# A change to a kernel

A Trainium2 kernel in raw Bass. Each change is traced through the code before it is run; then its result is given, and at the end why.

## The inputs

From the reference program:

~~~python
D_MODEL = 1024
BATCH = 1
SEQ = 256
DEPTH = 1
N_MIXERS = 3
N_HEADS = 16
HEAD_DIM = D_MODEL // N_HEADS
D_FF = 4 * D_MODEL
NORM_EPS = 1e-6
REL_BUCKETS = 32
REL_MAX_DIST = 128
MOBA_BLOCK = 256
MOBA_TOPK = 3
MOBA_Q_CHUNK = 16
A_IN_COLS = 3 * N_HEADS * HEAD_DIM
SWA_WINDOW = 128
SWA_BLOCK = 128
SWA_KV_HEADS = 2
SWA_GROUP = N_HEADS // SWA_KV_HEADS
B_IN_COLS = (N_HEADS + 2 * SWA_KV_HEADS) * HEAD_DIM
DSA_KV_RANK = D_MODEL // 4
DSA_IDX_HEADS = 8
DSA_IDX_DIM = 64
DSA_TOPK_MAX = 256
DSA_Q_CHUNK = 128
C_SPLITS = [N_HEADS * HEAD_DIM, DSA_KV_RANK, DSA_IDX_HEADS * DSA_IDX_DIM, DSA_IDX_DIM, DSA_IDX_HEADS]
C_IN_COLS = sum(C_SPLITS)
N_A = len(range(0, DEPTH, N_MIXERS))
N_B = len(range(1, DEPTH, N_MIXERS))
N_C = len(range(2, DEPTH, N_MIXERS))
kernel_name = "hybrid_moba_swa_dsa_trunk"
_drawn_inputs = setup_inputs
def setup_inputs(seed: int = 0) -> dict:
    key = jax.random.key(seed)
    ks = jax.random.split(key, 20)
    nrm = lambda k, shape, fan_in: jax.random.normal(k, shape, jnp.float32) * fan_in ** -0.5
    gain = lambda k, shape: 1.0 + 0.02 * jax.random.normal(k, shape, jnp.float32)
    D, HD = D_MODEL, N_HEADS * HEAD_DIM
    return {
        "x": jax.random.normal(ks[0], (BATCH, SEQ, D), jnp.float32),
        "rel_bias": 0.5 * jax.random.normal(ks[1], (REL_BUCKETS, N_HEADS), jnp.float32),
        "norm_mix": gain(ks[2], (DEPTH, D)),
        "norm_mlp": gain(ks[3], (DEPTH, D)),
        "mlp_up": nrm(ks[4], (DEPTH, D, D_FF), D),
        "mlp_down": nrm(ks[5], (DEPTH, D_FF, D), D_FF),
        "a_w_in": nrm(ks[6], (N_A, D, A_IN_COLS), D),
        "a_w_out": nrm(ks[7], (N_A, HD, D), HD),
        "b_w_in": nrm(ks[8], (N_B, D, B_IN_COLS), D),
        "b_sinks": 0.5 * jax.random.normal(ks[9], (N_B, N_HEADS), jnp.float32),
        "b_w_out": nrm(ks[10], (N_B, HD, D), HD),
        "c_w_in": nrm(ks[11], (N_C, D, C_IN_COLS), D),
        "c_kv_norm": gain(ks[12], (N_C, DSA_KV_RANK)),
        "c_w_uk": nrm(ks[13], (N_C, DSA_KV_RANK, N_HEADS, HEAD_DIM), DSA_KV_RANK),
        "c_w_uv": nrm(ks[14], (N_C, DSA_KV_RANK, N_HEADS, HEAD_DIM), DSA_KV_RANK),
        "c_w_out": nrm(ks[15], (N_C, HD, D), HD),
        "final_norm": gain(ks[16], (D,)),
    }
def setup_inputs(seed=0):
    import zlib
    import numpy as np
    out = dict(_drawn_inputs(seed))
    spreads = {}
    factors = {'norm_mix': 7.759, 'norm_mlp': 10.056, 'final_norm': 8.176}
    for name, (base, spread) in spreads.items():
        noise = np.random.default_rng([zlib.crc32(name.encode()), seed]).standard_normal(out[name].shape)
        drawn = base * np.exp(spread * noise) if base else spread * noise
        out[name] = __import__('jax').numpy.asarray(drawn.astype(out[name].dtype))
    for name, factor in factors.items():
        out[name] = (out[name] * factor).astype(out[name].dtype)
    return out
~~~

## The kernel

This version passes the check below. Parts that the changes do not touch are left out, as marked.

~~~python
from contextlib import ExitStack
import numpy as np
import concourse.bass as bass
from concourse import mybir
F32 = mybir.dt.float32
F32R = mybir.dt.float32r
ALU = mybir.AluOpType
ACT = mybir.ActivationFunctionType
P = 128
D = 1024
T = 256
TB = T // P
KB = D // P
HEADS = 16
DH = D // HEADS
PAIRS = HEADS // 2
F = 4 * D
CW = 256
CHUNKS_IN = D // CW
CHUNKS_OUT = D // CW
CHUNKS_UP = F // CW
CE = D * CW // P
HALF = CE // 2
SLOTS = 4
OUT0 = 3 * CHUNKS_IN
MLP0 = OUT0 + CHUNKS_OUT
WHOLE_MIX = 3
WHOLE = 1
SPLIT0 = 2 * (MLP0 - WHOLE)
PIECES = 4
FILL = 3
YT_FIRST = 5
ROOT = 1.0 / 32
assert ROOT * ROOT * D == 1.0
IN_PARTS = [(0, "v"), (0, "q"), (0, "k")] + [(c, part) for c in range(1, CHUNKS_IN) for part in "qkv"]
PART_BASE = {"q": 0, "k": D, "v": 2 * D}
BUCKETS = 32
MAX_DIST = 128
BV = P + T
EPS = 1e-6
MASKED = 3.0e38
SCALE = DH ** -0.5
HI, LO = 0, 1
def shape_constants():
    n = T - 1 - np.arange(T)
    exact = BUCKETS // 2
    large = exact + (np.log(np.maximum(n, 1) / exact) / np.log(MAX_DIST / exact) * (BUCKETS - exact)).astype(np.int64)
    bucket = np.where(n < exact, n, np.minimum(large, BUCKETS - 1))
    return {"bucket_onehot": (np.arange(BUCKETS)[:, None] == bucket[None, :]).astype(np.float32)}
def build(nc, x, rel_bias, norm_mix, norm_mlp, mlp_up, mlp_down, w_in, w_out, final_norm,
          bucket_onehot, out):
    x_rows = x[0].rearrange("(b p) d -> b p d", p=P)
    out_rows = out[0].rearrange("(b p) d -> b p d", p=P)
    w_in_v = w_in[0].rearrange("(k p) n -> p k n", p=P)
    w_out_v = w_out[0].rearrange("(k p) n -> p k n", p=P)
    up_v = mlp_up[0].rearrange("(k p) n -> p k n", p=P)
    down_v = mlp_down[0].rearrange("(k p) n -> p k n", p=P)
    bias_dram = nc.dram_tensor("bias_by_distance", [HEADS, BV], F32, kind="Internal").ap()
    with ExitStack() as ctx:
        def sb(name, shape, dt=F32):
            return ctx.enter_context(nc.sbuf_tensor(name, shape, dt))
        def sem(name):
            return ctx.enter_context(nc.semaphore(name))
        h_sb = sb("h_sb", [P, TB, D])
        y_sb = sb("y_sb", [P, TB, D])
        yT = sb("yT", [P, KB, 2, T], F32R)
        raw = sb("raw", [P, SLOTS, CE])
# ... lines 68 to 81 left out
        hT = sb("hT", [P, 2, 2, 2, T], F32R)
        gain = sb("gain", [P, D])
        squares = sb("squares", [P, 2, 512])
        mix_rows = sb("mix_rows", [KB, P])
# ... lines 86 to 92 left out
        rinv = sb("rinv", [P, 4, TB])
        stat = sb("stat", [P, 6, 6])
        SS0, SS1, SS2, PART_VAR, SD, RSTD = range(6)
        MEAN, INV, INV_ROOT = SS2, RSTD, SD
        bank = [ctx.enter_context(nc.psum_tensor(f"bank{i}", [P, 512], F32)) for i in range(8)]
        UNIT = [0, 1]
        FIRST_UNIT = {"q": [0, 1], "k": [4, 5]}
        SCORE = [2, 3, 4, 5]
        VALUES = [6, 7]
        MIX = 2
        BIAS = 3
        IDLE = 7
        ACC = [[0, 1], [2, 3]]
        UP = [4, 5]
        NORM = [[4, 5], [6, 7]]
        SPREAD = [4, 5]
        FIRST = [[4, 4, 6, 6, 5, 5, 5, 5], [6, 6, 6, 6, 7, 7, 7, 7]]
        raw_full = [sem(f"raw_full{i}") for i in range(SLOTS)]
        x_half = [sem(f"x_half{i}") for i in range(2)]
        x_next = sem("x_next")
        ident_made, tables_loaded = sem("ident_made"), sem("tables_loaded")
        mix_loaded, mix_turned, mix_ready = sem("mix_loaded"), sem("mix_turned"), sem("mix_ready")
        gain_next, bias_loaded = sem("gain_next"), sem("bias_loaded")
        bias_summed, bias_vec, bias_stored = sem("bias_summed"), sem("bias_vec"), sem("bias_stored")
        v_piece = [sem(f"v_piece{i}") for i in range(PIECES - 1)]
        q_first, fill_made, yf_done = sem("q_first"), sem("fill_made"), sem("yf_done")
        warm_made, sd_done = sem("warm_made"), sem("sd_done")
        square0_act, eps_made = sem("square0_act"), sem("eps_made")
        spread_done, yn_done, ylo0_pool = sem("spread_done"), sem("yn_done"), sem("ylo0_pool")
        hi_done, lo_done = sem("hi_done"), sem("lo_done")
        ss_early, ss_late, var_done = sem("ss_early"), sem("ss_late"), sem("var_done")
        gained, factor_done, inv_scaled = sem("gained"), sem("factor_done"), sem("inv_scaled")
        rstd_done, y_done = sem("rstd_done"), sem("y_done")
        yt_done, yhi_done, ylo_done = sem("yt_done"), sem("yhi_done"), sem("ylo_done")
        unit_done, v_ready, part_done, qk_ready = sem("unit_done"), sem("v_ready"), sem("part_done"), sem("qk_ready")
        scores_done, biased, exp_done = sem("scores_done"), sem("biased"), sem("exp_done")
        rinv_done, normed = sem("rinv_done"), sem("normed")
        pt_done, pt_ready = sem("pt_done"), sem("pt_ready")
        pv_done, othi_done, ot_ready = sem("pv_done"), sem("othi_done"), sem("ot_ready")
        mix_done, wout_used, h_done = sem("mix_done"), sem("wout_used"), sem("h_done")
        up_done, upart_done, z_done = sem("up_done"), sem("upart_done"), sem("z_done")
        s_done, hhi_done, hT_ready = sem("s_done"), sem("hhi_done"), sem("hT_ready")
        down_done, mlp_done, seeded = sem("down_done"), sem("mlp_done"), sem("seeded")
        mean_part, mean_done, inv_done = sem("mean_part"), sem("mean_done"), sem("inv_done")
        left_ready, right_ready, stored = sem("left_ready"), sem("right_ready"), sem("stored")
        block = ctx.enter_context(nc.Block())
        def cols(slot_tensor, slot):
            return slot_tensor[:, slot, :].rearrange("p (k n) -> p k n", k=KB)
        def rows(slot_tensor, slot):
            return slot_tensor[:, slot, :].rearrange("p (k n) -> p k n", k=2)
        def yN(ks, tb):
            return y_sb[:, tb, :].rearrange("p (k n) -> p k n", k=KB)[:, ks, :]
        def unit_of(c, part):
            return 2 * IN_PARTS.index((c, part))
        def unit_bank(c, part, i):
            return bank[FIRST_UNIT[part][i] if c == 0 else UNIT[i]]
        @block.sync
        def _(sp):
            def load(slot, src, split):
                if split is not None:
                    sp.wait_ge(lo_done, split)
                n = CE // src.shape[1]
                nc.sync.dma_start(raw[:, slot, :].rearrange("p (k n) -> p k n", n=n), src
                                  ).then_inc(raw_full[slot], 16)
            for b in range(2):
                own = slice(b * 512, (b + 1) * 512)
                nc.sync.dma_start(h_sb[:, 0, own], x_rows[0][:, own]).then_inc(x_half[b], 16)
            for i in range(PIECES):
                if i == 2:
                    nc.sync.dma_start(h_sb[:, 1, :], x_rows[1]).then_inc(x_next, 16)
                ks = slice(i * KB // PIECES, (i + 1) * KB // PIECES)
                nc.sync.dma_start(cols(raw, 0)[:, ks, :], w_in_v[:, ks, 2 * D:2 * D + CW]
                                  ).then_inc(v_piece[i] if i < PIECES - 1 else raw_full[0], 16)
            nc.sync.dma_start(cols(raw, 1)[:, 0:4, :], w_in_v[:, 0:4, 0:CW]).then_inc(q_first, 16)
            nc.sync.dma_start(cols(raw, 1)[:, 4:8, :], w_in_v[:, 4:8, 0:CW]).then_inc(raw_full[1], 16)
            for t, (c, part) in enumerate(IN_PARTS):
                if t > WHOLE:
                    own = slice(PART_BASE[part] + c * CW, PART_BASE[part] + (c + 1) * CW)
                    if t == SLOTS:
                        sp.wait_ge(unit_done, TB)
                    load(t % SLOTS, w_in_v[:, :, own], 2 * (t - SLOTS - WHOLE) + 2 if t > SLOTS else None)
            for q in range(CHUNKS_OUT):
                load(q, w_out_v[:, 2 * q:2 * q + 2, :], 2 * (OUT0 + q - SLOTS - WHOLE) + 2)
            with sp.Fori(0, CHUNKS_UP // 2) as i:
                for r in range(2):
                    load(2 * r, up_v[:, :, bass.ds(i * 2 * CW + r * CW, CW)], 8 * i + SPLIT0 - 6 + 4 * r)
                    load(2 * r + 1, down_v[:, bass.ds(i * 4 + 2 * r, 2), :], 8 * i + SPLIT0 - 4 + 4 * r)
            sp.wait_ge(left_ready, 1)
            nc.sync.dma_start(out_rows[0][:, 0:512], y_sb[:, 0, 0:512]).then_inc(stored, 16)
            for tb in range(TB):
                sp.wait_ge(right_ready, tb + 1)
                nc.sync.dma_start(out_rows[tb][:, 512:D], y_sb[:, tb, 512:D]).then_inc(stored, 16)
            sp.wait_ge(stored, 16 * 2 * TB)
            sp.wait_ge(bias_stored, 16)
        @block.gpsimd
        def _(pool):
            pool.wait_ge(warm_made, 1)
            nc.gpsimd.affine_select(ident[:], warm[:, 0:P], [[-1, P]], ALU.is_equal, 0.0, base=0,
                                    channel_multiplier=1).then_inc(ident_made, 1)
            nc.gpsimd.memset(bv_sb[:, T:BV], MASKED).then_inc(fill_made, 1)
            pool.wait_ge(fill_made, 1)
            pool.wait_ge(bias_vec, 1)
            nc.gpsimd.dma_start(bias_dram, bv_sb[:]).then_inc(bias_stored, 16)
            for b in range(2):
                pool.wait_ge(yhi_done, b + 1)
                ks, tok = slice(4 * b, 4 * b + 4), slice(0, P)
                nc.gpsimd.tensor_tensor(yT[:, ks, LO, tok], yN(ks, 0), yT[:, ks, HI, tok].bitcast(F32),
                                        ALU.subtract).then_inc(ylo0_pool, 1)
            pool.wait_ge(bias_stored, 16)
            pool.wait_ge(raw_full[2], 16)
            def tiles(a):
                src = bass.AP(tensor=bias_dram.tensor, offset=bias_dram.offset + a * (4 * BV),
                              ap=[[1, P], [BV, 4], [1, T]])
                nc.gpsimd.dma_start(bias_sb[:], src).then_inc(bias_loaded, 16)
            tiles(0)
            for a in range(1, CHUNKS_IN):
                pool.wait_ge(biased, 4 * a)
                tiles(a)
                if a == 2:
                    nc.gpsimd.dma_start(gain[:], norm_mlp.partition_broadcast(P).rearrange("p a d -> p (a d)")
                                        ).then_inc(gain_next, 16)
            pool.wait_ge(y_done, 2 * TB)
            nc.gpsimd.dma_start(gain[:], final_norm.partition_broadcast(P)).then_inc(gain_next, 16)
        @block.tensor
        def _(pe):
            mm = nc.tensor.matmul
            def transposes_first(tb):
                for k in range(KB):
                    if tb == 0 and k == 4:
                        pe.wait_ge(mix_loaded, 16)
                        nc.tensor.transpose(bank[MIX][:, 0:KB], mix_rows[:], ident[0:KB, 0:KB]).then_inc(mix_turned, 1)
                    if tb == 0 and k % 4 == 0:
                        pe.wait_ge(x_half[k // 4], 16)
                    if tb == 1 and k == 0:
                        pe.wait_ge(x_next, 16)
                    last = nc.tensor.transpose(bank[FIRST[tb][k]][:, k % 4 * P:(k % 4 + 1) * P],
# ... lines 229 to 231 left out
            def spread_factor(tb):
                pe.wait_ge(rstd_done, tb + 1)
                per_row = stat[:, tb, RSTD:RSTD + 1]
                same = bass.AP(tensor=per_row.tensor, offset=per_row.offset, ap=[per_row.ap[0], [0, P]])
                mm(bank[SPREAD[tb]][:, 0:P], same, ident[:], start=True, stop=True).then_inc(spread_done, 1)
            def transposes(tb, b):
                pe.wait_ge(y_done, 2 * tb + b + 1)
                for k in range(4):
                    last = nc.tensor.transpose(bank[NORM[tb][b]][:, k * P:(k + 1) * P],
                                               y_sb[:, tb, (4 * b + k) * P:(4 * b + k + 1) * P], ident[:])
                last.then_inc(yt_done, 1)
            def unit_free(n):
                if n < 2:
                    return
                c, part = (0, "q") if IN_PARTS[n // 2] == (1, "q") else IN_PARTS[n // 2 - 1]
                if part == "v":
                    pe.wait_ge(v_ready, 2 * c + n % 2 + 1)
                else:
                    pe.wait_ge(qk_ready, 4 * c + 2 * (part == "k") + n % 2 + 1)
            def v_first(tb):
                acc = bank[UNIT[tb]][:, 0:CW]
                wf = cols(raw, 0)
                for k in range(KB):
                    if k == 3 and tb == 0:
                        spread_factor(0)
                    if k == 4 and tb == 0:
                        transposes_first(1)
                    if k == 0 and tb == 1:
                        spread_factor(1)
                    if k in ((0, 2, 4) if tb == 0 else (0, 4)):
                        pe.wait_ge(yf_done, k // 2 + 1 if tb == 0 else k // 4 + 4)
                    if tb == 0 and k % (KB // PIECES) == 0:
                        i = k // (KB // PIECES)
                        pe.wait_ge(v_piece[i] if i < PIECES - 1 else raw_full[0], 16)
                    last = mm(acc, yF[:, k, tb * P:(tb + 1) * P], wf[:, k, :], start=(k == 0), stop=(k == KB - 1))
                last.then_inc(unit_done, 1)
            def v_unit(c, tb):
# ... lines 269 to 273 left out
                acc = bank[UNIT[tb]][:, 0:CW]
                tok = slice(tb * P, (tb + 1) * P)
                for k in range(KB):
                    mm(acc, yT[:, k, HI, tok], wh[:, k, :], start=(k == 0), stop=False)
# ... lines 278 to 280 left out
            def qk_unit(c, part, i):
                n = unit_of(c, part)
                pe.wait_ge(lo_done, n + 2 - 2 * WHOLE)
                unit_free(n + i)
                wide(bank[UNIT[i]], n // 2 % SLOTS, i)
                narrow(bank[UNIT[i]], n // 2 % SLOTS, i).then_inc(unit_done, 1)
            def first_tile(part):
                n = unit_of(0, part)
                wh, wl = cols(w_hi, n // 2), cols(w_lo, n // 2)
                for i in range(2):
                    if part == "q":
                        unit_free(n + i)
                    for k in range(KB):
                        if i == 0 and k % 4 == 0:
                            pe.wait_ge(hi_done, n - 2 * WHOLE + k // 4 + 1)
                        if i == 0 and k % 4 == 0 and part == "q":
                            pe.wait_ge(ylo0_pool, k // 4 + 1)
                            pe.wait_ge(ylo_done, k // 4 + 1)
                        mm(unit_bank(0, part, i)[:], wh[:, k, i * P:(i + 1) * P], yT[:, k, :, :], start=(k == 0),
                           stop=False, skip_group_check=True)
                for i in range(2):
                    for k in range(KB):
                        if i == 0 and k % 4 == 0:
                            pe.wait_ge(lo_done, n - 2 * WHOLE + k // 4 + 1)
                        last = mm(unit_bank(0, part, i)[:, 0:T], wl[:, k, i * P:(i + 1) * P], yT[:, k, HI, :],
                                  start=False, stop=(k == KB - 1), skip_group_check=True)
                    last.then_inc(unit_done, 1)
            def wide(dst, slot, i):
                wh = cols(w_hi, slot)
                for k in range(KB):
                    mm(dst[:], wh[:, k, i * P:(i + 1) * P], yT[:, k, :, :], start=(k == 0), stop=False,
                       skip_group_check=True)
            def narrow(dst, slot, i):
                wl = cols(w_lo, slot)
                for k in range(KB):
                    last = mm(dst[:, 0:T], wl[:, k, i * P:(i + 1) * P], yT[:, k, HI, :], start=False,
                              stop=(k == KB - 1), skip_group_check=True)
                return last
            def scores(a):
                for p in range(2):
                    pe.wait_ge(qk_ready, 4 * a + 3 + p)
                    heads = [(bank[SCORE[2 * p + h]], slice(h * DH, (h + 1) * DH)) for h in range(2)]
                    for dst, dims in heads:
                        mm(dst[:, 0:P], qT[dims, p, P:T], kT[dims, p, 0:P], start=True, stop=True)
                    for dst, dims in heads:
                        mm(dst[:, P:3 * P], qT[dims, p, 0:P], kT[dims, p, :], start=True, stop=True
                           ).then_inc(scores_done, 1)
            def probs_T(a, p):
                for h in range(2):
                    pe.wait_ge(normed, 4 * a + 2 * p + h + 1)
                    for b in range(3):
                        last = nc.tensor.transpose(bank[SCORE[2 * p + h]][:, (2 - b) * P:(3 - b) * P],
                                                   probs[:, 2 * p + h, b * P:(b + 1) * P], ident[:])
                    last.then_inc(pt_done, 1)
            def values(a):
# ... lines 336 to 338 left out
                for p in range(2):
                    pe.wait_ge(pt_ready, 4 * a + 2 * p + 2)
                    heads = [(bank[VALUES[p]][h * DH:(h + 1) * DH, :], 2 * p + h,
                              slice((2 * p + h) * DH, (2 * p + h + 1) * DH)) for h in range(2)]
                    for dst, s, own in heads:
                        mm(dst[:, 0:T], v_sb[:, a % 2, 0, own], pT[:, s, P:3 * P], start=True, stop=False)
                    for dst, s, own in heads:
                        last = mm(dst[:, 0:P], v_sb[:, a % 2, 1, own], pT[:, s, 0:P], start=False, stop=True)
                    last.then_inc(pv_done, 1)
            def accumulate(lhs, slot, r, tb, start, stop, halves=(0, 1)):
                wh, wl = rows(w_hi, slot), rows(w_lo, slot)
                for l, w, first in ((HI, wh, start), (HI, wl, False), (LO, wh, False)):
                    for c in halves:
                        last = mm(bank[ACC[tb][c]][:], lhs(l), w[:, r, c * 512:(c + 1) * 512],
                                  start=first, stop=(stop and l == LO), skip_group_check=True)
                return last
            def mix(tb, k):
                q = k // 2
                pe.wait_ge(lo_done, 2 * (OUT0 + q - WHOLE) + 2)
                pe.wait_ge(ot_ready, k + 1)
                last = accumulate(lambda l: oT[:, k, l, tb * P:(tb + 1) * P], q, k % 2, tb, k == 0, False)
                if tb == 1 and k % 2:
                    last.then_inc(wout_used, 1)
            def mix_last():
                pe.wait_ge(lo_done, SPLIT0)
                pe.wait_ge(ot_ready, PAIRS)
                for c in range(2):
                    for k in (PAIRS - 2, PAIRS - 1):
                        last = accumulate(lambda l: oT[:, k, l, 0:P], 3, k % 2, 0, False, k == PAIRS - 1, (c,))
                    last.then_inc(mix_done, 1)
            def mix_columns(c):
                for k in range(WHOLE_MIX, PAIRS):
                    last = accumulate(lambda l: oT[:, k, l, P:T], k // 2, k % 2, 1, False, k == PAIRS - 1, (c,))
                    if c == 1 and k in (3, 5):
                        last.then_inc(wout_used, 1)
                    if c == 1 and k == PAIRS - 3:
                        transposes(1, 0)
                last.then_inc(mix_done, 1)
            def up(f, par, last=False):
                pe.wait_ge(hi_done, 4 * f + SPLIT0 + 2)
                for i in range(2):
                    pe.wait_ge(z_done, 2 * f + i - 1)
                    wide(bank[UP[i]], 2 * par, i)
                    if i == 0 and last:
                        pe.wait_ge(lo_done, 4 * f + SPLIT0 + 2)
                    if last:
# ... lines 385 to 389 left out
            def up_first_narrow(i, b):
                pe.wait_ge(lo_done, SPLIT0 + 2)
                pe.wait_ge(yhi_done, 2 * TB + TB + b + 1)
                pe.wait_ge(ylo_done, TB + i + 1)
                wl = cols(w_lo, 0)
                for k in range(4 * b, 4 * b + 4):
                    mm(bank[UP[i]][:, 0:T], wl[:, k, i * P:(i + 1) * P], yT[:, k, HI, :], start=(k == 0), stop=False,
                       skip_group_check=True)
            def up_first_wide(i, ks):
                pe.wait_ge(ylo_done, 5 + ks[0] // 4)
                wh = cols(w_hi, 0)
                for k in ks:
                    last = mm(bank[UP[i]][:], wh[:, k, i * P:(i + 1) * P], yT[:, k, :, :], start=False,
                              stop=(k == KB - 1), skip_group_check=True)
                if ks[-1] == KB - 1:
                    last.then_inc(up_done, 1)
            def down(f, par, tb, first=False):
                if tb == 0:
                    pe.wait_ge(lo_done, 4 * f + SPLIT0 + 4)
                    pe.wait_ge(hT_ready, 2 * f + 2)
                if first:
                    pe.wait_ge(seeded, 2 * tb + 2)
                for i in range(2):
                    last = accumulate(lambda l: hT[:, par, i, l, tb * P:(tb + 1) * P], 2 * par + 1, i, tb,
                                      False, False)
                return last
            def down_last(tb):
                pe.wait_ge(lo_done, 4 * CHUNKS_UP + SPLIT0)
                pe.wait_ge(hT_ready, 2 * CHUNKS_UP)
                for c in range(2):
                    for i in range(2):
                        last = accumulate(lambda l: hT[:, 1, i, l, tb * P:(tb + 1) * P], 3, i, tb, False,
                                          i == 1, (c,))
                    last.then_inc(mlp_done, 1)
            def step(f, par, first=False):
                up(f + 1, 1 - par)
                down(f, par, 0, first)
                down(f, par, 1, first).then_inc(down_done, 1)
            def idle_product():
                mm(bank[IDLE][:, 0:256], warm[:, 0:P], warm[:], start=True, stop=True)
# ... lines 430 to 496 left out
        def _(act):
            def hi(slot, half, full, used=None):
                act.wait_ge(raw_full[slot], full)
                if used is not None:
                    act.wait_ge(used[0], used[1])
                part_of = slice(half * HALF, (half + 1) * HALF)
                nc.scalar.copy(w_hi[:, slot, part_of], raw[:, slot, part_of]).then_inc(hi_done, 1)
            def hi_tile(t, half):
                hi(t % SLOTS, half, 16 * (t // SLOTS + 1), (unit_done, 2 * (t - SLOTS) + 2) if t > SLOTS else None)
            def hi_mlp(f, par, down, half, used):
                hi(2 * par + down, half, 8 * (f - par) + 16 * (MLP0 // SLOTS + 1), used)
            def norm_square(n, tb, b, ready, signal):
                act.wait_ge(*ready)
                own = slice(b * 512, (b + 1) * 512)
                nc.scalar.activation(squares[:, b, :], h_sb[:, tb, own], ACT.Square, scale=ROOT,
                                     accum_out=stat[:, TB * n + tb, SS0 + b:SS0 + b + 1]).then_inc(signal, 1)
            def seed(tb):
                act.wait_ge(mean_done, tb + 1)
                for c in range(2):
                    own = slice(c * 512, (c + 1) * 512)
                    nc.scalar.activation(bank[ACC[tb][c]][:], h_sb[:, tb, own], ACT.Copy,
                                         scale=stat[:, TB + tb, MEAN:MEAN + 1]).then_inc(seeded, 1)
            def out_square(tb, c, signal):
                act.wait_ge(inv_scaled, tb + 1)
                act.wait_ge(mlp_done, 2 * tb + c + 1)
                nc.scalar.activation(squares[:, c, :], bank[ACC[tb][c]][:], ACT.Square,
                                     scale=stat[:, TB + tb, INV_ROOT:INV_ROOT + 1],
                                     accum_out=stat[:, 2 * TB + tb, SS0 + c:SS0 + c + 1]).then_inc(signal, 1)
            def out_left(tb):
                act.wait_ge(factor_done, tb + 1)
                act.wait_ge(gained, tb + 1)
                nc.scalar.activation(y_sb[:, tb, 0:512], y_sb[:, tb, 0:512], ACT.Copy,
                                     scale=stat[:, 2 * TB + tb, SS2:SS2 + 1]).then_inc(left_ready, 1)
            def norm_root(i, last, squared, varied):
                act.wait_ge(*squared)
                act.wait_ge(var_done, varied)
                nc.scalar.activation(stat[:, i, SD:SD + 1], stat[:, i, last:last + 1], ACT.Sqrt,
                                     bias=stat[:, i, PART_VAR:PART_VAR + 1]).then_inc(sd_done, 1)
            def yT_hi_first(tb, b):
                act.wait_ge(yn_done, 2 * tb + b + 1)
                ks, tok = slice(4 * b, 4 * b + 4), slice(tb * P, (tb + 1) * P)
                nc.scalar.copy(yT[:, ks, HI, tok], yN(ks, tb)).then_inc(yhi_done, 1)
            def yT_hi(tb, b):
                act.wait_ge(yt_done, YT_FIRST + 2 * tb + b + 1)
                nc.scalar.copy(yT[:, 4 * b:4 * b + 4, HI, tb * P:(tb + 1) * P],
                               bank[NORM[tb][b]][:].rearrange("p (k n) -> p k n", k=4)).then_inc(yhi_done, 1)
            def v_scaled(tb):
                act.wait_ge(unit_done, tb + 1)
                act.wait_ge(rstd_done, tb + 1)
                nc.scalar.activation(v_sb[:, 0, tb, :], bank[UNIT[tb]][:, 0:CW], ACT.Copy,
                                     scale=stat[:, tb, RSTD:RSTD + 1]).then_inc(v_ready, 1)
            def v_copy(c, tb):
                act.wait_ge(unit_done, unit_of(c, "v") + tb + 1)
                nc.scalar.copy(v_sb[:, c % 2, tb, :], bank[UNIT[tb]][:, 0:CW]).then_inc(v_ready, 1)
            def qk_part(c, part_, i):
                act.wait_ge(unit_done, unit_of(c, part_) + i + 1)
                if (c, part_) in ((0, "k"), (1, "q")):
                    act.wait_ge(qk_ready, 2 * c + i + 1)
                nc.scalar.activation(part[:, i, :], unit_bank(c, part_, i)[:, T:2 * T], ACT.Copy,
                                     scale=-SCALE if part_ == "q" else 1.0).then_inc(part_done, 1)
            def softmax_exp(a, s):
                act.wait_ge(biased, 4 * a + s + 1)
                for tb, own in ((0, slice(0, P)), (1, slice(P, 3 * P))):
                    last = nc.scalar.activation(probs[:, s, own], probs[:, s, own], ACT.Exp,
                                                bias=negmax[:, s, tb:tb + 1], scale=-1.0,
                                                accum_out=rowsum[:, s, tb:tb + 1])
                last.then_inc(exp_done, 1)
            def out_hi(a, p):
                act.wait_ge(pv_done, 2 * a + p + 1)
                nc.scalar.copy(oT[:, 2 * a + p, HI, :], bank[VALUES[p]][:, T - 1::-1]).then_inc(othi_done, 1)
            def up_part(f, i):
                act.wait_ge(up_done, 2 * f + i + 1)
                nc.scalar.copy(part[:, i, :], bank[UP[i]][:, T:2 * T]).then_inc(upart_done, 1)
            def h_hi(f, par, i):
                act.wait_ge(s_done, 2 * f + i + 1)
                nc.scalar.copy(hT[:, par, i, HI, :], s_sb[:, i, :]).then_inc(hhi_done, 1)
            def step(f, par, first=False, last=False):
                if not first:
                    for half in range(2):
                        hi_mlp(f + 1, 1 - par, 1, half, (down_done, f))
                for i in range(2):
                    up_part(f + 1, i)
                    if not last:
                        hi_mlp(f + 2, par, 0, i, (up_done, 2 * f + 2))
                    h_hi(f + 1, 1 - par, i)
# ... lines 582 to 585 left out
            act.wait_ge(x_half[0], 16)
            nc.scalar.activation(squares[:, 0, :], h_sb[:, 0, 0:512], ACT.Square, scale=ROOT,
                                 accum_out=stat[:, 0, SS0:SS0 + 1]).then_inc(square0_act, 1)
            act.wait_ge(x_half[1], 16)
            nc.scalar.activation(squares[:, 1, :], h_sb[:, 0, 512:D], ACT.Square, scale=ROOT,
                                 accum_out=stat[:, 0, SS1:SS1 + 1]).then_inc(square0_act, 1)
            norm_root(0, SS1, (square0_act, 2), 1)
            act.wait_ge(bias_summed, 1)
            nc.scalar.activation(bv_sb[:, 0:T], bank[BIAS][0:HEADS, 0:T], ACT.Copy, scale=-1.0).then_inc(bias_vec, 1)
            act.wait_ge(x_next, 16)
            act.wait_ge(square0_act, 2)
            nc.scalar.activation(squares[:].rearrange("p b n -> p (b n)"), h_sb[:, 1, :], ACT.Square, scale=ROOT,
                                 accum_out=stat[:, 1, SS0:SS0 + 1]).then_inc(square0_act, 1)
            act.wait_ge(eps_made, 1)
            norm_root(1, SS0, (square0_act, 3), 1)
# ... lines 601 to 662 left out
            for half in range(2):
                hi_mlp(0, 0, 0, half, (wout_used, 1))
            norm_square(1, 0, 0, (h_done, 1), ss_early)
            norm_square(1, 0, 1, (h_done, 2), ss_late)
            seed(0)
# ... lines 668 to 672 left out
            hi_mlp(1, 1, 0, 0, (wout_used, 3))
            act.wait_ge(ss_early, 1)
            norm_square(1, 1, 0, (h_done, 3), ss_early)
            yT_hi(1, 1)
            hi_mlp(1, 1, 0, 1, (wout_used, 3))
            hi_mlp(1, 1, 1, 0, (mix_done, 4))
            for i in range(2):
                up_part(0, i)
            for i in range(2):
                h_hi(0, 0, i)
            hi_mlp(1, 1, 1, 1, (mix_done, 4))
            act.wait_ge(ss_late, 1)
            norm_square(1, 1, 1, (h_done, 4), ss_late)
            seed(1)
            step(0, 0, first=True)
            step(1, 1)
            with act.Fori(2, CHUNKS_UP - 2, 2) as f:
                step(f, 0)
                step(f + 1, 1)
            step(CHUNKS_UP - 2, 0, last=True)
            for tb in range(TB):
                act.wait_ge(ss_early, TB + tb)
                out_square(tb, 0, ss_early)
                act.wait_ge(ss_late, TB + tb)
                out_square(tb, 1, ss_late)
                norm_root(2 * TB + tb, SS1, (ss_late, TB + tb + 1), tb + 2)
                out_left(tb)
            act.wait_ge(left_ready, TB)
            nc.scalar.dma_start(out_rows[1][:, 0:512], y_sb[:, 1, 0:512]).then_inc(stored, 16)
        @block.vector
        def _(dve):
            v = nc.vector
            def f32(ap):
                return ap.bitcast(F32)
            def lo(slot, half, count):
                dve.wait_ge(hi_done, count + 1)
                own = slice(half * HALF, (half + 1) * HALF)
                v.tensor_tensor(w_lo[:, slot, own], raw[:, slot, own], f32(w_hi[:, slot, own]), ALU.subtract
                                ).then_inc(lo_done, 1)
            def lo_tile(t, half):
                lo(t % SLOTS, half, 2 * (t - WHOLE) + half)
            def lo_mlp(f, par, down, half):
                lo(2 * par + down, half, 4 * f + SPLIT0 + 2 * down + half)
            def part_mean(tb):
                i = 2 * TB + tb
                dve.wait_ge(ss_early, TB + tb + 1)
                v.tensor_scalar(stat[:, i, PART_VAR:PART_VAR + 1], stat[:, i, SS0:SS0 + 1], EPS, None, ALU.add
                                ).then_inc(var_done, 1)
            def gain_rows(tb, b):
                if tb == 0 and b == 0:
                    dve.wait_ge(gain_next, 16)
                dve.wait_ge(h_done, 2 * tb + b + 1)
                own = slice(b * 512, (b + 1) * 512)
                v.tensor_tensor(y_sb[:, tb, own], h_sb[:, tb, own], gain[:, own], ALU.mult).then_inc(y_done, 1)
            def mean_inverse(tb):
                i = TB + tb
                dve.wait_ge(ss_early, tb + 1)
                v.tensor_scalar(stat[:, i, PART_VAR:PART_VAR + 1], stat[:, i, SS0:SS0 + 1], EPS, None, ALU.add
                                ).then_inc(mean_part, 1)
                dve.wait_ge(ss_late, tb + 1)
                dve.wait_ge(mean_part, tb + 1)
                v.tensor_tensor(stat[:, i, MEAN:MEAN + 1], stat[:, i, SS1:SS1 + 1],
                                stat[:, i, PART_VAR:PART_VAR + 1], ALU.add).then_inc(mean_done, 1)
                dve.wait_ge(mean_done, tb + 1)
                v.reciprocal(stat[:, i, INV:INV + 1], stat[:, i, MEAN:MEAN + 1]).then_inc(inv_done, 1)
                dve.wait_ge(inv_done, tb + 1)
                v.tensor_scalar(stat[:, i, INV_ROOT:INV_ROOT + 1], stat[:, i, INV:INV + 1], ROOT, None, ALU.mult
                                ).then_inc(inv_scaled, 1)
            def gain_left(tb):
                if tb == 0:
                    dve.wait_ge(gain_next, 32)
                dve.wait_ge(ss_early, TB + tb + 1)
                v.tensor_tensor(y_sb[:, tb, 0:512], bank[ACC[tb][0]][:], gain[:, 0:512], ALU.mult).then_inc(gained, 1)
            def out_right(tb):
                i = 2 * TB + tb
                dve.wait_ge(sd_done, TB + tb + 1)
                v.reciprocal(stat[:, i, RSTD:RSTD + 1], stat[:, i, SD:SD + 1]).then_inc(rstd_done, 1)
                dve.wait_ge(rstd_done, TB + tb + 1)
                v.tensor_tensor(stat[:, i, SS2:SS2 + 1], stat[:, TB + tb, INV:INV + 1], stat[:, i, RSTD:RSTD + 1],
                                ALU.mult).then_inc(factor_done, 1)
                dve.wait_ge(factor_done, tb + 1)
                v.scalar_tensor_tensor(y_sb[:, tb, 512:D], bank[ACC[tb][1]][:], stat[:, i, SS2:SS2 + 1],
                                       gain[:, 512:D], ALU.mult, ALU.mult).then_inc(right_ready, 1)
            def root_inverse(tb):
                dve.wait_ge(sd_done, tb + 1)
                v.reciprocal(stat[:, tb, RSTD:RSTD + 1], stat[:, tb, SD:SD + 1]).then_inc(rstd_done, 1)
            def yT_scaled(tb, b):
                if b == 0:
                    dve.wait_ge(spread_done, tb + 1)
                dve.wait_ge(yf_done, 2 * tb + b + 2)
                ks, tok = slice(4 * b, 4 * b + 4), slice(tb * P, (tb + 1) * P)
                per_row = bank[SPREAD[tb]][:, 0:P]
                spread = bass.AP(tensor=per_row.tensor, offset=per_row.offset,
                                 ap=[per_row.ap[0], [0, 4], per_row.ap[1]])
                v.tensor_tensor(yN(ks, tb), yF[:, ks, tok], spread, ALU.mult).then_inc(yn_done, 1)
            def yT_whole(tb, k0, n, ready):
                dve.wait_ge(yt_done, ready)
                turned = bank[FIRST[tb][k0]][:, k0 % 4 * P:(k0 % 4 + n) * P].rearrange("p (k n) -> p k n", k=n)
                per_dim = mixT[:, k0:k0 + n]
                spread = bass.AP(tensor=per_dim.tensor, offset=per_dim.offset, ap=[*per_dim.ap, [0, P]])
                v.tensor_tensor(yF[:, k0:k0 + n, tb * P:(tb + 1) * P], turned, spread, ALU.mult).then_inc(yf_done, 1)
            def yT_lo_first(b):
                dve.wait_ge(yhi_done, 2 + b + 1)
                ks, tok = slice(4 * b, 4 * b + 4), slice(P, T)
                v.tensor_tensor(yT[:, ks, LO, tok], yN(ks, 1), f32(yT[:, ks, HI, tok]), ALU.subtract
                                ).then_inc(ylo_done, 1)
            def yT_lo(tb, b):
                dve.wait_ge(yhi_done, 2 * (TB + tb) + b + 1)
                v.tensor_tensor(yT[:, 4 * b:4 * b + 4, LO, tb * P:(tb + 1) * P],
                                bank[NORM[tb][b]][:].rearrange("p (k n) -> p k n", k=4),
                                f32(yT[:, 4 * b:4 * b + 4, HI, tb * P:(tb + 1) * P]), ALU.subtract
                                ).then_inc(ylo_done, 1)
            def qk_sum(c, part_, i):
                dve.wait_ge(part_done, 4 * c + 2 * (part_ == "k") + i + 1)
                dst = qT[:, i, ::-1] if part_ == "q" else kT[:, i, :]
                v.scalar_tensor_tensor(dst, unit_bank(c, part_, i)[:, 0:T], -SCALE if part_ == "q" else 1.0, part[:, i, :],
                                       ALU.mult, ALU.add).then_inc(qk_ready, 1)
            def add_bias(a, s):
                if s == 0:
                    dve.wait_ge(bias_loaded, a * 16 + 16)
                dve.wait_ge(scores_done, 4 * a + s + 1)
                for tb, own, bias in ((0, slice(0, P), slice(P, T)), (1, slice(P, 3 * P), slice(0, T))):
                    last = v.tensor_tensor_reduce(probs[:, s, own], bank[SCORE[s]][:, own], bias_sb[:, s, bias],
                                                  1.0, MASKED, ALU.add, ALU.min,
                                                  negmax[:, s, tb:tb + 1])
                last.then_inc(biased, 1)
            def pT_copy(a, s):
                dve.wait_ge(pt_done, 4 * a + s + 1)
                v.tensor_copy(pT[:, s, :], bank[SCORE[s]][:, 0:3 * P]).then_inc(pt_ready, 1)
            def sum_inverse(a, s):
                dve.wait_ge(exp_done, 4 * a + s + 1)
                v.reciprocal(rinv[:, s, :], rowsum[:, s, :]).then_inc(rinv_done, 1)
            def normalise(a, s):
                dve.wait_ge(rinv_done, 4 * a + s + 1)
                for tb, own in ((0, slice(0, P)), (1, slice(P, 3 * P))):
                    last = v.tensor_scalar(probs[:, s, own], probs[:, s, own], rinv[:, s, tb:tb + 1], None, ALU.mult)
                last.then_inc(normed, 1)
            def softmax(a, unit=None):
                add_bias(a, 0)
                add_bias(a, 1)
                if unit is not None:
                    qk_sum(unit, "q", 0)
                sum_inverse(a, 0)
                add_bias(a, 2)
                normalise(a, 0)
                sum_inverse(a, 1)
                add_bias(a, 3)
                normalise(a, 1)
            def softmax_rest(a):
                sum_inverse(a, 2)
                sum_inverse(a, 3)
                normalise(a, 2)
                normalise(a, 3)
            def out_lo(a, p):
                dve.wait_ge(othi_done, 2 * a + p + 1)
                v.tensor_tensor(oT[:, 2 * a + p, LO, :], bank[VALUES[p]][:, T - 1::-1],
                                f32(oT[:, 2 * a + p, HI, :]), ALU.subtract).then_inc(ot_ready, 1)
            def residual(tb, c):
                dve.wait_ge(mix_done, 2 * tb + c + 1)
                own = slice(c * 512, (c + 1) * 512)
                v.tensor_tensor(h_sb[:, tb, own], bank[ACC[tb][c]][:], h_sb[:, tb, own], ALU.add).then_inc(h_done, 1)
            def up_sum(f, i):
                dve.wait_ge(upart_done, 2 * f + i + 1)
                v.tensor_tensor(z_sb[:, i, :], bank[UP[i]][:, 0:T], part[:, i, :], ALU.add).then_inc(z_done, 1)
                dve.wait_ge(z_done, 2 * f + i + 1)
                v.scalar_tensor_tensor(s_sb[:, i, :], z_sb[:, i, :], 0.0, z_sb[:, i, :], ALU.max, ALU.mult
                                       ).then_inc(s_done, 1)
            def h_lo(f, par, i):
                dve.wait_ge(hhi_done, 2 * f + i + 1)
                v.tensor_tensor(hT[:, par, i, LO, :], s_sb[:, i, :], f32(hT[:, par, i, HI, :]), ALU.subtract
                                ).then_inc(hT_ready, 1)
            def step(f, par, last=False):
                for half in range(2):
                    lo_mlp(f + 1, 1 - par, 1, half)
                for i in range(2):
                    up_sum(f + 1, i)
                    if not last:
                        lo_mlp(f + 2, par, 0, i)
                    h_lo(f + 1, 1 - par, i)
            v.memset(warm[:], 1.0).then_inc(warm_made, 1)
            v.memset(stat[:, 1, PART_VAR:PART_VAR + 1], EPS).then_inc(eps_made, 1)
            dve.wait_ge(ident_made, 1)
            dve.wait_ge(mix_turned, 1)
            v.tensor_copy(mixT[:], bank[MIX][:, 0:KB]).then_inc(mix_ready, 1)
            dve.wait_ge(square0_act, 1)
            v.tensor_scalar(stat[:, 0, PART_VAR:PART_VAR + 1], stat[:, 0, SS0:SS0 + 1], EPS, None, ALU.add
                            ).then_inc(var_done, 1)
            dve.wait_ge(mix_ready, 1)
# ... lines 861 to 937 left out
                yT_lo(0, b)
            lo_mlp(0, 0, 1, 0)
            yT_lo(1, 0)
            residual(1, 1)
            gain_rows(1, 1)
            lo_mlp(0, 0, 1, 1)
            yT_lo(1, 1)
            lo_mlp(1, 1, 0, 0)
            for i in range(2):
                up_sum(0, i)
            lo_mlp(1, 1, 0, 1)
            for i in range(2):
                h_lo(0, 0, i)
            lo_mlp(1, 1, 1, 0)
            mean_inverse(1)
            lo_mlp(1, 1, 1, 1)
            for i in range(2):
                up_sum(1, i)
                lo_mlp(2, 0, 0, i)
                h_lo(1, 1, i)
            step(1, 1)
            with dve.Fori(2, CHUNKS_UP - 2, 2) as f:
                step(f, 0)
                step(f + 1, 1)
            step(CHUNKS_UP - 2, 0, last=True)
            for tb in range(TB):
                gain_left(tb)
                part_mean(tb)
                out_right(tb)
_INS = ["x", "rel_bias", "norm_mix", "norm_mlp", "mlp_up", "mlp_down", "a_w_in", "a_w_out", "final_norm"]
def kernel(**inputs):
    import concourse.bacc as _bacc
    from concourse.bass_utils import run_bass_kernel_spmd as _run
    nc = _bacc.Bacc("TRN2", target_bir_lowering=False, num_devices=1)
    arrays, args = {}, []
    for name, a in [(n, np.ascontiguousarray(inputs[n])) for n in _INS] + list(shape_constants().items()):
        arrays[f"in_{name}_dram"] = a
        args.append(nc.dram_tensor(f"in_{name}_dram", a.shape, mybir.dt.from_np(a.dtype), kind="ExternalInput").ap())
    out = nc.dram_tensor("out_0_dram", (1, T, D), F32, kind="ExternalOutput").ap()
    build(nc, *args, out)
    r = _run(nc, [arrays], core_ids=[0])
    return r.results[0]["out_0_dram"]
~~~

## The check

Each version is built for the chip and then run in the instruction-level simulator with its race detector on. The run must end, and the outputs must be finite and agree with the reference within bounds. A version can fail by a data race, a semaphore race, a deadlock, NaN or inf, wrong values, a read of memory that it has not written, or a refusal by the build. The simulator fills memory that was never written with NaN and refuses most reads of bytes that still belong to an earlier tile. The race detector takes semaphore waits and drains, with what follows from them, as order. Queue order serves between TensorE's matmuls and transposes, except in the row-tile case below; on another engine it does not order a compute instruction's write after an earlier compute instruction's read, whatever the distance. It also counts as data races, when nothing orders them, two engines on one PSUM bank and 32-partition quadrant, reads included; two matmuls from different row tiles of one tiling mode into one bank and quadrant; and two Pool instructions in which different Q7 cores both read or both write the same 16 partitions, the cores being counted from each operand's start partition. A wait on an engine's compute instruction covers its earlier compute instructions. Most reads of SBUF or PSUM bytes last written under another tensor's name are refused, padding included.

## Change 1, to the kernel above

~~~diff
--- before.py
+++ after.py
@@ -121,7 +121,7 @@
         spread_done, yn_done, ylo0_pool = sem("spread_done"), sem("yn_done"), sem("ylo0_pool")
         hi_done, lo_done = sem("hi_done"), sem("lo_done")
         ss_early, ss_late, var_done = sem("ss_early"), sem("ss_late"), sem("var_done")
-        gained, factor_done, inv_scaled = sem("gained"), sem("factor_done"), sem("inv_scaled")
+        gained, inv_scaled = sem("gained"), sem("inv_scaled")
         rstd_done, y_done = sem("rstd_done"), sem("y_done")
         yt_done, yhi_done, ylo_done = sem("yt_done"), sem("yhi_done"), sem("ylo_done")
         unit_done, v_ready, part_done, qk_ready = sem("unit_done"), sem("v_ready"), sem("part_done"), sem("qk_ready")
@@ -134,7 +134,7 @@
         s_done, hhi_done, hT_ready = sem("s_done"), sem("hhi_done"), sem("hT_ready")
         down_done, mlp_done, seeded = sem("down_done"), sem("mlp_done"), sem("seeded")
         mean_part, mean_done, inv_done = sem("mean_part"), sem("mean_done"), sem("inv_done")
-        left_ready, right_ready, stored = sem("left_ready"), sem("right_ready"), sem("stored")
+        out_ready, stored = sem("out_ready"), sem("stored")
         block = ctx.enter_context(nc.Block())
         def cols(slot_tensor, slot):
             return slot_tensor[:, slot, :].rearrange("p (k n) -> p k n", k=KB)
@@ -177,11 +177,11 @@
                 for r in range(2):
                     load(2 * r, up_v[:, :, bass.ds(i * 2 * CW + r * CW, CW)], 8 * i + SPLIT0 - 6 + 4 * r)
                     load(2 * r + 1, down_v[:, bass.ds(i * 4 + 2 * r, 2), :], 8 * i + SPLIT0 - 4 + 4 * r)
-            sp.wait_ge(left_ready, 1)
-            nc.sync.dma_start(out_rows[0][:, 0:512], y_sb[:, 0, 0:512]).then_inc(stored, 16)
             for tb in range(TB):
-                sp.wait_ge(right_ready, tb + 1)
-                nc.sync.dma_start(out_rows[tb][:, 512:D], y_sb[:, tb, 512:D]).then_inc(stored, 16)
+                for b in range(2):
+                    own = slice(b * 512, (b + 1) * 512)
+                    sp.wait_ge(out_ready, 2 * tb + b + 1)
+                    nc.sync.dma_start(out_rows[tb][:, own], y_sb[:, tb, own]).then_inc(stored, 16)
             sp.wait_ge(stored, 16 * 2 * TB)
             sp.wait_ge(bias_stored, 16)
         @block.gpsimd
@@ -522,11 +522,6 @@
                 nc.scalar.activation(squares[:, c, :], bank[ACC[tb][c]][:], ACT.Square,
                                      scale=stat[:, TB + tb, INV_ROOT:INV_ROOT + 1],
                                      accum_out=stat[:, 2 * TB + tb, SS0 + c:SS0 + c + 1]).then_inc(signal, 1)
-            def out_left(tb):
-                act.wait_ge(factor_done, tb + 1)
-                act.wait_ge(gained, tb + 1)
-                nc.scalar.activation(y_sb[:, tb, 0:512], y_sb[:, tb, 0:512], ACT.Copy,
-                                     scale=stat[:, 2 * TB + tb, SS2:SS2 + 1]).then_inc(left_ready, 1)
             def norm_root(i, last, squared, varied):
                 act.wait_ge(*squared)
                 act.wait_ge(var_done, varied)
@@ -696,9 +691,6 @@
                 act.wait_ge(ss_late, TB + tb)
                 out_square(tb, 1, ss_late)
                 norm_root(2 * TB + tb, SS1, (ss_late, TB + tb + 1), tb + 2)
-                out_left(tb)
-            act.wait_ge(left_ready, TB)
-            nc.scalar.dma_start(out_rows[1][:, 0:512], y_sb[:, 1, 0:512]).then_inc(stored, 16)
         @block.vector
         def _(dve):
             v = nc.vector
@@ -738,21 +730,24 @@
                 dve.wait_ge(inv_done, tb + 1)
                 v.tensor_scalar(stat[:, i, INV_ROOT:INV_ROOT + 1], stat[:, i, INV:INV + 1], ROOT, None, ALU.mult
                                 ).then_inc(inv_scaled, 1)
-            def gain_left(tb):
-                if tb == 0:
+            def out_gain(tb, b):
+                if tb == 0 and b == 0:
                     dve.wait_ge(gain_next, 32)
-                dve.wait_ge(ss_early, TB + tb + 1)
-                v.tensor_tensor(y_sb[:, tb, 0:512], bank[ACC[tb][0]][:], gain[:, 0:512], ALU.mult).then_inc(gained, 1)
-            def out_right(tb):
+                dve.wait_ge(inv_done, tb + 1)
+                dve.wait_ge(mlp_done, 2 * tb + b + 1)
+                own = slice(b * 512, (b + 1) * 512)
+                v.scalar_tensor_tensor(y_sb[:, tb, own], bank[ACC[tb][b]][:], stat[:, TB + tb, INV:INV + 1],
+                                       gain[:, own], ALU.mult, ALU.mult).then_inc(gained, 1)
+            def scale_rows(tb, b):
                 i = 2 * TB + tb
-                dve.wait_ge(sd_done, TB + tb + 1)
-                v.reciprocal(stat[:, i, RSTD:RSTD + 1], stat[:, i, SD:SD + 1]).then_inc(rstd_done, 1)
-                dve.wait_ge(rstd_done, TB + tb + 1)
-                v.tensor_tensor(stat[:, i, SS2:SS2 + 1], stat[:, TB + tb, INV:INV + 1], stat[:, i, RSTD:RSTD + 1],
-                                ALU.mult).then_inc(factor_done, 1)
-                dve.wait_ge(factor_done, tb + 1)
-                v.scalar_tensor_tensor(y_sb[:, tb, 512:D], bank[ACC[tb][1]][:], stat[:, i, SS2:SS2 + 1],
-                                       gain[:, 512:D], ALU.mult, ALU.mult).then_inc(right_ready, 1)
+                if b == 0:
+                    dve.wait_ge(sd_done, TB + tb + 1)
+                    v.reciprocal(stat[:, i, RSTD:RSTD + 1], stat[:, i, SD:SD + 1]).then_inc(rstd_done, 1)
+                    dve.wait_ge(gained, 2 * tb + 2)
+                    dve.wait_ge(rstd_done, TB + tb + 1)
+                own = slice(b * 512, (b + 1) * 512)
+                v.tensor_scalar(y_sb[:, tb, own], y_sb[:, tb, own], stat[:, i, RSTD:RSTD + 1], None, ALU.mult
+                                ).then_inc(out_ready, 1)
             def root_inverse(tb):
                 dve.wait_ge(sd_done, tb + 1)
                 v.reciprocal(stat[:, tb, RSTD:RSTD + 1], stat[:, tb, SD:SD + 1]).then_inc(rstd_done, 1)
@@ -961,9 +956,11 @@
                 step(f + 1, 1)
             step(CHUNKS_UP - 2, 0, last=True)
             for tb in range(TB):
-                gain_left(tb)
+                out_gain(tb, 0)
                 part_mean(tb)
-                out_right(tb)
+                out_gain(tb, 1)
+                scale_rows(tb, 0)
+                scale_rows(tb, 1)
 _INS = ["x", "rel_bias", "norm_mix", "norm_mlp", "mlp_up", "mlp_down", "a_w_in", "a_w_out", "final_norm"]
 def kernel(**inputs):
     import concourse.bacc as _bacc
~~~

### Trace

**Step 1. The diff, hunk by hunk.**
- Hunk 1: drops semaphore `factor_done`.
- Hunk 2: replaces `left_ready` and `right_ready` by `out_ready`.
- Hunk 3: SP now issues all four output DMAs, `y_sb[:, tb, own]` to `out_rows[tb][:, own]`, each after `out_ready >= 2*tb+b+1`; `stored` total stays 64.
- Hunk 4: removes ACT's `out_left` (waits on `factor_done` and `gained`, in-place scale of `y_sb[:, tb, 0:512]`).
- Hunk 5: removes the `out_left` call, the `left_ready` wait and ACT's output DMA.
- Hunk 6: `gain_left` and `out_right` become `out_gain(tb, b)`, which reads `bank[ACC[tb][b]]`, `stat[:, TB+tb, INV]` and `gain` and writes `y_sb`, and `scale_rows(tb, b)`, which writes `stat[:, 2*TB+tb, RSTD]` and scales `y_sb` in place.
- Hunk 7: the DVE tail order becomes `out_gain(tb,0)`, `part_mean(tb)`, `out_gain(tb,1)`, `scale_rows(tb,0)`, `scale_rows(tb,1)`.

**Step 2. Waits that leave with the removed blocks.**
- `gain_left` held `dve.wait_ge(ss_early, TB + tb + 1)` before reading `bank[ACC[tb][0]]`.
- `out_right` held `dve.wait_ge(sd_done, TB + tb + 1)` before reading `bank[ACC[tb][1]]`.
- `out_left` held waits on `factor_done` and `gained`; its work is gone from ACT.

The first two waits stood between DVE's PSUM read and ACT's read of the same bank. `out_gain` carries these instead: `gain_next >= 32`, `inv_done >= tb+1`, `mlp_done >= 2*tb+b+1`.

**Step 3. Semaphore values in the tail.**
`ss_early` gets 1 and 2 from `norm_square(1, 0, 0)` and `norm_square(1, 1, 0)`, then 3 and 4 from `out_square(0, 0)` and `out_square(1, 0)`. `ss_late` counts the same way for `c = 1`. `sd_done` gets 1 and 2 from the first two `norm_root` calls, and 3 and 4 from the tail calls. `mlp_done` is incremented in `down_last(tb)` once per `c`; the calls lie in omitted lines, and the unchanged `out_square` waits fix the values:

| tb, c | bank | `mlp_done` |
|---|---|---|
| 0, 0 | 0 | 1 |
| 0, 1 | 1 | 2 |
| 1, 0 | 2 | 3 |
| 1, 1 | 3 | 4 |

**Step 4. Bank 0, tb = 0, b = 0. Does anything separate ACT from DVE on this bank?**
ACT runs `act.wait_ge(ss_early, 2)`, then in `out_square` waits for `inv_scaled >= 1` and `mlp_done >= 1`, and reads: `nc.scalar.activation(squares[:, c, :], bank[ACC[tb][c]][:], ACT.Square, ...)`.

DVE runs `out_gain(0, 0)`: it waits for `gain_next >= 32`, `inv_done >= 1` and `mlp_done >= 1`, and reads: `v.scalar_tensor_tensor(y_sb[:, tb, own], bank[ACC[tb][b]][:], ...)`.

Direction ACT before DVE: `gain_next` comes from the Pool DMA that follows `y_done >= 4`. `inv_done` comes from DVE's own `mean_inverse`. `mlp_done` comes from PE, whose `down_last` waits only on `lo_done` and `hT_ready`. The earlier DVE waits in `step(CHUNKS_UP - 2, 0, last=True)` reach ACT only as far as `h_hi` (through `hhi_done`), which precedes `out_square` in ACT's stream. The wait `ss_early >= 3` sits in `part_mean(0)`, which is issued after `out_gain(0, 0)`. No wait covers ACT's read.

Direction DVE before ACT: `out_gain` increments `gained`. After the change the only printed wait on `gained` is DVE's own in `scale_rows`. `inv_scaled >= 1` was met long before, in `mean_inverse(0)`. ACT learns nothing of DVE's read.

Both instructions are released by the same increment, `mlp_done = 1`, and both read all 128 partitions of bank 0. The Trainium skill, page "PSUM — Partial Sum Buffer", states that two different engines on one bank and quadrant at once raise `PSUM_COLLISION`, a ScalarE read against a VectorE read included. The check counts this pair as a data race. The suspicion stands: an unordered bank conflict on bank 0.

**Step 5. Bank 1, tb = 0, b = 1.**
`part_mean(0)` waits for `ss_early >= 3`, which covers `out_square(0, 0)` and earlier ACT instructions only. `out_gain(0, 1)` then waits for `mlp_done >= 2` and reads bank 1. ACT's `out_square(0, 1)` reads bank 1 after `ss_late >= 2` and `mlp_done >= 2`, and increments `ss_late` to 3. DVE never waits for `ss_late >= 3`; `sd_done >= 3`, which would cover it, comes only in `scale_rows(0, 0)`, after the read. A second unordered pair results.

**Step 6. Banks 2 and 3, the last trip, tb = 1.**
`out_gain(1, 0)` follows `sd_done >= 3`, which covers ACT up to `norm_root(4, ...)`. `out_square(1, 0)` on bank 2 comes later in ACT's stream, and its waits (`ss_early >= 3`, `inv_scaled >= 2`, `mlp_done >= 3`) do not involve `gained`. For bank 3, `ss_early >= 4` covers `out_square(1, 0)` but not `out_square(1, 1)`. The same conflict repeats on both banks.

**Step 7. Same-engine order in `scale_rows`.**
`dve.wait_ge(gained, 2 * tb + 2)` gives 2 for tb = 0 and 4 for tb = 1. `out_gain` increments `gained` twice per tb, so both halves of `y_sb[:, tb]` are complete before the in-place scale; the wait made at b = 0 also stands ahead of b = 1. `rstd_done` has 1 and 2 from `root_inverse`, then 3 and 4 here, matching `TB + tb + 1`. The scalar `stat[:, TB+tb, INV]` is covered by `inv_done >= tb+1`. These accesses are ordered.

**Step 8. Earlier readers of `y_sb` and the writer of `gain`.**
PE's `transposes` read `y_sb` before the `down_last` matmuls, and `mlp_done` is an increment on a later PE instruction, so the new write in `out_gain` follows those reads. For `gain`, `gain_next >= 32` stands before the first `out_gain`, and the value 32 needs both DMAs complete. Closed by those two waits.

**Step 9. Deadlock and counts.**
ACT's tail `norm_root` waits for `var_done >= tb+2`, given by `part_mean(tb)`, which needs `ss_early >= 3+tb` from `out_square(tb, 0)`; that needs only `mlp_done` and `inv_scaled`. `scale_rows(tb, 0)` needs `sd_done >= 3+tb` from that `norm_root`. The chain has no cycle. `out_ready` reaches 1, 2, 3, 4 on DVE alone, in the order SP waits for it. Four DMAs give `stored` = 64 = `16 * 2 * TB`.

**Step 10. Operands and values.**
`out_gain` has one PSUM tensor input, one SBUF tensor input and an SBUF pointer scalar, all fp32 from partition 0; the PSUM page allows VectorE one tensor input from PSUM. The result is acc · INV · gain · RSTD, the product that the old code formed through `SS2` = INV · RSTD. Only the rounding order changes.

**Step 11. Forecast.**
Counts, operands and values hold, and no hang arises. The fault is the loss of the `ss_early` and `sd_done` waits ahead of DVE's PSUM reads. It does not depend on the schedule, since no wait orders ACT's `out_square` and DVE's `out_gain` in either direction. The run is expected to stop with a data race, a PSUM bank conflict first met on bank 0 at `mlp_done = 1`, with banks 1, 2 and 3 behind it.

Verdict before the run: it fails with a data race (chance of passing: 3 in 100).

### Result

The version failed with a data race.

~~~text
PsumBankConflict: PSUM bank conflict (core 0): Activation READ(bank0) and the earlier DVE READ(bank0) both use PSUM bank 0, partitions 0-31, and nothing orders them: the earlier instruction is DVE instruction #380 and engine Activation is only synchronized with DVE instructions through #379.
Prior Instruction I-2350 : DVE TensorScalarPtr wait:S[mlp_done]>=1 out=[dt.float32@y_sb_set:[[2048, 128], [1, 512]]] in=[dt.float32@bank0_set:[[512, 128], [1, 512]], dt.float32@stat_set+17:[[36, 128], [1, 1]], dt.float32@gain_set:[[1024, 128], [1, 512]]] op0=AluOpType.mult reverse0=False op1=AluOpType.mult reverse1=False apply_transpose=False is_tensor_scalar_addr=False is_scalar_tensor_tensor=True is_tensor_tensor_scan=False negate_second_output=False  update:S[gained]++1
Current Instruction I-1808 : ACT Activation wait:S[mlp_done]>=1 out=[dt.float32@squares_set:[[1024, 128], [1, 512]], dt.float32@stat_set+24:[[36, 128], [1, 1]]] in=[dt.float32@bank0_set:[[512, 128], [1, 512]], 0, dt.float32@stat_set+16:[[36, 128], [1, 1]], 0] func=ActivationFunctionType.Square  update:S[ss_early]++1
~~~

## Trying a fix

Step 4 found it: DVE #380, I-2350, is `out_gain(0, 0)`; Activation I-1808 is `out_square(0, 0, ss_early)`, synchronized only through DVE #379. Both wait for `mlp_done >= 1` and read bank 0. Waiting on that half's square also mends steps 5 and 6.

~~~diff
--- before.py
+++ after.py
@@ -735,5 +735,5 @@
                     dve.wait_ge(gain_next, 32)
                 dve.wait_ge(inv_done, tb + 1)
-                dve.wait_ge(mlp_done, 2 * tb + b + 1)
+                dve.wait_ge(ss_late if b else ss_early, TB + tb + 1)
                 own = slice(b * 512, (b + 1) * 512)
                 v.scalar_tensor_tensor(y_sb[:, tb, own], bank[ACC[tb][b]][:], stat[:, TB + tb, INV:INV + 1],
~~~

Counts 3 and 4 of `ss_early` and `ss_late` come from `out_square` on the very bank that `out_gain` reads next, and that instruction itself waited for `mlp_done`, so PE stays covered. `out_square(tb, 1)` precedes `norm_root` in ACT's stream and needs nothing from `out_gain(tb, 1)`, so no cycle arises. The remaining risk is a second fault, hidden so far, in the new output stores or the in-place scaling; the printed waits show none. Chance of passing: 93 in 100.

The patched version passed the check.

The pass bears out the cause, and the patch cures the fault; no chip run was made. Each half of `out_gain` now waits for ACT's square of the same bank, and the wait on `mlp_done` is kept through ACT's own. Given up is DVE's start straight at `mlp_done`, an overlap that the same quadrants of one bank do not allow. The rest of the change stays. Banks 1 to 3 were not tested alone.

## Why change 1 failed

The rule, stated by the check and by the Trainium skill, page "PSUM — Partial Sum Buffer": two engines must not access one bank and quadrant at once, reads against reads included. The original kernel kept it with the `ss_early` wait in `gain_left` and the `sd_done` wait in `out_right`.

The fault is one that a chip can meet (not run): that page reports `PSUM_COLLISION`, status 1004, and mostly wrong read data when ScalarE and VectorE reads of one bank and quadrant overlap.

The trace in hindsight. Step 4 decided it, and it holds: it named the bank, the pair and the shared release that the message shows. Step 3's table rested on `down_last` calls in left-out lines; the message shows both instructions waiting as its first row has it, but not PE's increment. Step 7's values 1 and 2 of `rstd_done` rested on `root_inverse` calls in left-out lines, and step 8's order of `transposes` before `down_last` rested partly on PE's left-out calls. Step 9's list of what `out_square(tb, 0)` needs omits the wait `ss_early >= TB + tb` ahead of it; ACT's own earlier squares meet that wait, so no cycle follows. The conflicts of steps 5 and 6 are not reported, since the message names only bank 0; they follow from the code, and the patched version does not have them, its DVE reads waiting on `ss_early` and `ss_late`.

To carry over. When a change removes or replaces a wait ahead of an access to a PSUM bank, list every access by another engine to the same bank and quadrant, reads included, and check that waits or drains, with what follows from them, still order each pair in one direction or the other. A wait on a ScalarE statistic such as `ss_early` may be what kept the two engines apart on the bank.
